# A change to a kernel

A Trainium2 kernel in raw Bass. Each change is traced through the code before it is run; then its result is given, and at the end why.

## The inputs

From the reference program:

~~~python
D_MODEL = 1024
BATCH = 1
SEQ = 128
DEPTH = 2
DEC_BATCH = 1
DEC_SEQ = 256
PAST_LEN = 128
GRID_W = 64
N_MIXERS = 2
N_SSD_LAYERS = (DEPTH + 1) // 2
N_GDN_LAYERS = DEPTH // 2
SSD_D_INNER = 2 * D_MODEL
SSD_HEADDIM = 64
SSD_HEADS = SSD_D_INNER // SSD_HEADDIM
SSD_GROUPS = 8
SSD_STATE = 128
SSD_CONV = 3
SSD_CHUNK = 128
SSD_XBC = SSD_D_INNER + 2 * SSD_GROUPS * SSD_STATE
SSD_IN = SSD_D_INNER + SSD_XBC + 2 * SSD_HEADS
GDN_K_HEADS = 8
GDN_V_HEADS = 16
GDN_HEAD_K = 128
GDN_HEAD_V = 128
GDN_QK = GDN_K_HEADS * GDN_HEAD_K
GDN_V = GDN_V_HEADS * GDN_HEAD_V
GDN_QKV = 2 * GDN_QK + GDN_V
GDN_CONV = 3
GDN_CHUNK = 64
GDN_IN = GDN_QKV + GDN_V + 4 * GDN_V_HEADS
D_FF = 2816
FFN_CONV = 3
DEEPNORM_ALPHA = (2.0 * DEPTH) ** 0.25
DEEPNORM_BETA = (8.0 * DEPTH) ** -0.25
LN_EPS = 1e-5
RMS_EPS = 1e-6
kernel_name = 'bidir_ssd_gdn_prefix_dit_step'
~~~

The reference program's inputs, by name, type and shape:

~~~text
x_prompt: float32 [1, 128, 1024]
x_sample: float32 [1, 256, 1024]
state_ssd_fwd: float32 [1, 1, 32, 64, 128]
state_ssd_bwd: float32 [1, 1, 32, 64, 128]
state_gdn_fwd: float32 [1, 1, 16, 128, 128]
state_gdn_bwd: float32 [1, 1, 16, 128, 128]
c: float32 [1, 1024]
c_ctx: float32 [1024]
w_ada: float32 [2, 1024, 6144]
b_ada: float32 [2, 6144]
ln_g: float32 [2, 2, 1024]
ln_b: float32 [2, 2, 1024]
ssd_w_in: float32 [1, 1024, 6208]
ssd_conv_w: float32 [1, 3, 4096]
ssd_conv_b: float32 [1, 4096]
ssd_dt_bias: float32 [1, 2, 32]
ssd_a_log: float32 [1, 2, 32]
ssd_d: float32 [1, 32]
ssd_norm_w: float32 [1, 2048]
ssd_w_out: float32 [1, 2048, 1024]
gdn_w_in: float32 [1, 1024, 6208]
gdn_conv_w: float32 [1, 3, 4096]
gdn_dt_bias: float32 [1, 2, 16]
gdn_a_log: float32 [1, 2, 16]
gdn_norm_w: float32 [1, 128]
gdn_w_out: float32 [1, 2048, 1024]
ffn_w_up: float32 [2, 1024, 5632]
ffn_conv_w: float32 [2, 3, 3, 2816]
ffn_conv_b: float32 [2, 2816]
ffn_w_down: float32 [2, 2816, 1024]
~~~

## The kernel

This version passes the check below. Parts that the changes do not touch are left out, as marked.

~~~python
from contextlib import ExitStack
import concourse.bass as bass
from concourse import mybir
F32 = mybir.dt.float32
F32R = mybir.dt.float32r
BF16 = mybir.dt.bfloat16
ALU = mybir.AluOpType
ACT = mybir.ActivationFunctionType
AX_X = mybir.AxisListType.X
P = 128
DEPTH = 2
D = 1024
DT = D // P
TOK = 384
# ... lines 15 to 18 left out
N_IN = 49
CONV_T = 32
# ... lines 21 to 25 left out
KT_IN = DT
KT_DOWN = FF_T // 2
ADA_T = 6 * DT
# ... lines 29 to 31 left out
SSD_H, SSD_P, SSD_G = 32, 64, 8
GDN_H, GDN_KH = 16, 8
LEVELS = 7
RAW = 4
ADA_1 = 2 * DT
SPL = 2
VEC = {}
_at = 0
for _name, _n in (("b_ada", 2 * 48), ("ln_g", 2 * 2 * DT), ("ln_b", 2 * 2 * DT), ("conv_w", 2 * CONV_T * 3),
                  ("conv_b", 2 * CONV_T), ("dt_bias", 2), ("a_log", 2), ("d_skip", 16), ("ssd_norm", 16),
# ... lines 42 to 46 left out
class Idx:
    def __init__(self, base, i=None, step=0):
        self.base, self.i, self.step = base, i, step
    def __mul__(self, n):
        return Idx(self.base * n, self.i, self.step * n)
    def __add__(self, n):
        return Idx(self.base + n, self.i, self.step)
    @property
    def val(self):
        return self.base if self.i is None else self.i * self.step + self.base
    def mod(self, m):
        assert self.i is None or self.step % m == 0
        return self.base % m
    def div(self, m):
        assert self.i is None or self.step % m == 0
        return Idx(self.base // m, self.i, self.step // m)
def steps(eng, lo, hi, body):
    n = (hi - lo) // 4
    if n > 1:
        with eng.Fori(0, n) as i:
            for k in range(4):
                body(Idx(lo + k, i, 4))
        lo += 4 * n
    for k in range(lo, hi):
        body(Idx(k))
class Phase:
    def __init__(self, name, kind, n, kt, src, raw0, own0):
        self.name, self.kind, self.n, self.kt, self.src = name, kind, n, kt, src
        self.raw0, self.own0 = raw0, own0
def trunk(nc, io):
    ctx = ExitStack()
    with ctx:
        def sem(name):
            return ctx.enter_context(nc.semaphore(name))
# ... lines 81 to 87 left out
        def put(name, shape, dt, at=None):
            where = top[0] if at is None else at
            if at is None:
# ... lines 91 to 96 left out
        ada = put("ada", [P, 2, 48, 2], F32)
        raw = put("raw", [P, RAW, KT_DOWN * P], F32)
        xr = put("xr", [P, DT, TOK], F32)
        ZW = 2 * ADA_1 - 2
# ... lines 101 to 105 left out
        whi = put("whi", [P, SPL, KT_DOWN * P], F32R)
        wlo = put("wlo", [P, SPL, KT_DOWN * P], F32R)
# ... lines 108 to 114 left out
        proj = put("proj", [P, 48, TOK], F32, at=proj0)
        conv_out = proj[:, 0:CONV_T, :]
        gate = proj[:, CONV_T:48, :]
# ... lines 118 to 127 left out
            a, b = VEC[name]
            return vec[:, a:b]
        eps = v("eps")
        ident, ones = mask("ident"), mask("ones")
        cond = v("cond").rearrange("p (k c) -> p k c", c=2)
# ... lines 133 to 142 stand in the diff
                ("gdn_out", "split", N_OUT, KT_IN, io["w_out"][1]),
                ("up1", "split", 2 * FF_T, KT_IN, io["w_up"][1]), ("down1", "split", N_DOWN, KT_DOWN, io["w_down"][1])):
            order.append(Phase(name, kind, n, kt, src, raw_n, own_n[kind]))
            raw_n += n
            own_n[kind] += n
        phase = {p.name: p for p in order}
        consts_in, x_in = sem("consts_in"), sem("x_in")
        raw_in = [sem(f"raw_in{s}") for s in range(RAW)]
        ada_used = sem("ada_used")
        hi_ready = sem("hi_ready")
        lo_ready = sem("lo_ready")
        blk_done = sem("blk_done")
# ... lines 155 to 161 left out
        conv_silu = sem("conv_silu")
        gate_done = sem("gate_done")
# ... lines 164 to 174 left out
        dt_abs, dt_exp, dt_one, dt_ln, dt_rows, dt_tr, dt_tok, dt_cum, dt_dec, dt_last, dt_ch = (
            sem(x) for x in ("dt_abs", "dt_exp", "dt_one", "dt_ln", "dt_rows", "dt_tr", "dt_tok", "dt_cum", "dt_dec",
                             "dt_last", "dt_ch"))
        out_done = sem("out_done")
        def used(b):
# ... lines 180 to 197 stand in the diff
            act.wait_ge(blk_done, (s + 1).val)
            act.activation(whi[:, s.mod(SPL), 0:p.kt * P], raw[:, b.mod(RAW), 0:p.kt * P], ACT.Copy).then_inc(hi_ready, 1)
        def split_lo(pool, p):
            def one(j):
                b, s = j + p.raw0, j + p.own0
                pool.wait_ge(hi_ready, (s + 1).val)
                pool.tensor_tensor(wlo[:, s.mod(SPL), 0:p.kt * P], raw[:, b.mod(RAW), 0:p.kt * P],
                                   whi[:, s.mod(SPL), 0:p.kt * P].bitcast(F32), ALU.subtract).then_inc(lo_ready, 1)
            steps(pool, 0, p.n, one)
        def multiply(pe, p, lo, hi, q, rhi, rlo, free, free0, banks):
            pe.sem_inc(free, banks)
            def one(j):
                s, t, half = j + p.own0, j.div(q), j.base % q
                pe.wait_ge(lo_ready, (s + 1).val)
                if half == 0:
                    pe.wait_ge(free, (t + (free0 + 1 - lo)).val)
                out = ps[:, t.mod(banks), 0:TOK]
                for k in range(p.kt):
                    a = whi[:, s.mod(SPL), k * P:(k + 1) * P]
                    b = wlo[:, s.mod(SPL), k * P:(k + 1) * P]
                    r = half * p.kt + k
                    pe.matmul(out, a, rhi[:, r, :], start=(r == 0), stop=False)
                    pe.matmul(out, a, rlo[:, r, :], start=False, stop=False)
                    mm = pe.matmul(out, b, rhi[:, r, :], start=False, stop=(r == q * p.kt - 1))
                mm.then_inc(blk_done, 1)
            steps(pe, lo, hi, one)
        def tile_done(eng, p, t, q=1):
            eng.wait_ge(blk_done, ((t + 1) * q + (p.own0 + SPL)).val)
        def staggered(eng, p, split, runs):
            for k in range(2):
                split(Idx(k))
            for lo, hi, evacuate in runs:
# ... lines 230 to 233 left out
                if ahead > lo:
                    steps(eng, lo, ahead, both)
                for k in range(max(lo, ahead), hi):
                    evacuate(Idx(k))
# ... lines 238 to 240 left out
        ada_flat = ada[:, :, :, :].rearrange("p l n c -> p (l n) c")
        arow = put("arow", [P, P], F32)
        def ada_block(pe, b, bank, k, n):
            pe.wait_ge(raw_in[b.mod(RAW)], ((b.div(RAW) + 1) * 16).val)
            for t in range(DT):
                mm = pe.matmul(ps[0:2 * n, bank, 0:P], scond[:, t, ZW - 2 * k:ZW - 2 * k + 2 * n],
                               raw[:, b.mod(RAW), t * P:(t + 1) * P],
                               start=(k == 0 and t == 0), stop=(k == n - 1 and t == DT - 1))
            mm.then_inc(ada_used, 1)
        def ada_columns(pe, n, bank):
            pe.matmul(ps[:, bank, 0:2 * n], arow[0:2 * n, :], ident[0:2 * n, 0:2 * n], start=True, stop=True).then_inc(ada_tr, 1)
        def ada_bias(dve, bank, first, n):
            return dve.tensor_tensor(ada_flat[:, bass.ds(first, n), :],
                                     ps[:, bank, 0:2 * n].rearrange("p (n c) -> p n c", c=2),
                                     v("b_ada")[:, bass.ds(first, n)].unsqueeze(2).to_broadcast([P, n, 2]), ALU.add)
        def ada_scale(dve, lay, part):
            w = ada[:, lay, part * DT:(part + 1) * DT, :]
            return dve.tensor_scalar(w, w, 1.0, None, ALU.add)
        def ada_first_pe(pe):
            pe.wait_ge(cond_silu, 1)
            for j in range(ADA_1):
                ada_block(pe, Idx(j), 5, j, ADA_1)
            pe.wait_ge(ada_row, 1)
            ada_columns(pe, ADA_1, 5)
        def ada_rows(act, bank, n):
            act.activation(arow[0:2 * n, :], ps[0:2 * n, bank, 0:P], ACT.Copy).then_inc(ada_row, 1)
        def ada_first_act(act):
            act.wait_ge(ada_used, ADA_1)
            ada_rows(act, 5, ADA_1)
        def ada_first_dve(dve):
            dve.wait_ge(ada_tr, 1)
            ada_bias(dve, 5, 0, ADA_1).then_inc(ada_ready, 1)
            dve.wait_ge(ada_ready, 1)
            ada_scale(dve, 0, 1).then_inc(ada_ready, 1)
        ADA_STEPS = 2 + SSD_G + 3
        SEQS = ((0, P, 0), (P, TOK, 1))
        def modulate_hi(act, m):
            lay, part = m // 2, 3 * (m % 2)
            act.wait_ge(ada_ready, ADA_STEPS if m else 2)
            for t in range(DT):
                act.wait_ge(ln_x, DT * (m - 1) + t + 1) if m else (act.wait_ge(x_in, 16) if t == 0 else None)
                for a, b, c in SEQS:
                    i = act.activation(hhi[:, t, a:b], xr[:, t, a:b], ACT.Identity,
                                       bias=ada[:, lay, part * DT + t, c:c + 1],
                                       scale=ada[:, lay, (part + 1) * DT + t, c:c + 1])
                i.then_inc(h_hi, 1)
        def modulate_lo(dve, m):
            lay, part = m // 2, 3 * (m % 2)
            dve.wait_ge(ada_ready, ADA_STEPS if m else 2)
            for t in range(DT):
                dve.wait_ge(ln_x, DT * (m - 1) + t + 1) if m else (dve.wait_ge(x_in, 16) if t == 0 else None)
                for a, b, c in SEQS:
                    i = dve.tensor_scalar(hmod[:, t, a:b], xr[:, t, a:b], ada[:, lay, (part + 1) * DT + t, c:c + 1],
# ... lines 294 to 336 left out
        def in_act(act, lay):
# ... lines 338 to 340 left out
            def conv_centre(t):
                tile_done(act, p, t)
                act.wait_ge(conv_silu, (t + (32 * lay + 1)).val)
                act.activation(evac[:, t.mod(2), :], ps[:, t.mod(4), 0:TOK], ACT.Identity,
                               bias=cb[:, bass.ds(t.val, 1)], scale=cw[:, t.val, 1:2]).then_inc(centre, 1)
            def silu(t):
                act.wait_ge(conv_done, (t + (36 * lay + 4 + 1)).val)
                act.activation(proj[:, t.val, :], evac[:, t.mod(2), :], ACT.Silu).then_inc(conv_silu, 1)
# ... lines 349 to 351 left out
            def gate_tile(t):
                tile_done(act, p, t)
                act.activation(proj[:, t.val, :], ps[:, t.mod(4), 0:TOK], ACT.Silu).then_inc(gate_done, 1)
# ... lines 355 to 406 left out
        def up_act(act, lay):
# ... lines 408 to 410 left out
            def tile_centre(j):
# ... lines 412 to 414 left out
                act.activation(evac[:, t.mod(2), :], ps[:, j.mod(4), 0:TOK], ACT.Identity,
                               bias=fb[:, bass.ds(t.val, 1)], scale=fw[:, t.val, 4:5]).then_inc(f_centre, 1)
# ... lines 417 to 498 left out
        def decay_dve(dve, lay):
# ... lines 500 to 505 left out
            tile_done(dve, phase[("ssd_in", "gdn_in")[lay]], Idx(48))
# ... lines 507 to 531 left out
            if lay == 0:
                dve.tensor_tensor(wdt, dec_s[:, :, 64:128], tok_s[:, 0], ALU.mult).then_inc(dt_last, 1)
            else:
                dve.tensor_tensor(bec, dec_g[:, :, 0:32], tok_g[:, :, 32:64], ALU.mult).then_inc(dt_last, 1)
# ... lines 536 to 557 left out
        stg = tmp("stg", [P, 2, 4, TOK])
        s0 = tmp("s0", [P, 2, 2, 256])
# ... lines 560 to 571 left out
        st_sb = tmp("st_sb", [P, 2, 512])
        ADA_G = (2 * ADA_T - ADA_1) // SSD_G
        s_stg = [sem(f"s_stg{k}") for k in range(2)]
        s_out = [sem(f"s_out{k}") for k in range(2)]
        (s_a, s_xtok, s_gm, s_r, s_seg, s_exp, s_ge, s_xw, s_st, s_dec, s_new, s_stout, s_xdt, s_mm, s_yc, s_y,
         s_yt, s_vt, s_v) = (sem(x) for x in (
             "s_a", "s_xtok", "s_gm", "s_r", "s_seg", "s_exp", "s_ge", "s_xw", "s_st", "s_dec", "s_new", "s_stout",
             "s_xdt", "s_mm", "s_yc", "s_y", "s_yt", "s_vt", "s_v"))
        s_it = sem("s_it")
        def groups(eng, body):
            with eng.Fori(0, SSD_G // 2) as i:
                for b in range(2):
                    body(Idx(b, i, 2), lambda c, b=b, i=i: Idx(3 * b + c, i, 6), b)
        def tokens(c):
            return slice(c * P, (c + 1) * P)
        def heads(ap, n):
# ... lines 588 to 607 stand in the diff
                    act.wait_ge(s_a, (u(c) + 1).val)
                    act.wait_ge(s_xdt, (u(c) + 1).val)
                    act.wait_ge(s_st, (u(c) + 1).val)
                    act.activation(xtok[:, b, c, :], ps[:, c, 0:TOK], ACT.Copy).then_inc(s_xtok, 1)
                act.wait_ge(s_st, (u(0) + 7).val)
                act.wait_ge(s_out[b], (g.div(2) * 16 + 16).val)
                act.activation(st_sb[:, b, :], ps[:, 7, :], ACT.Copy).then_inc(s_stout, 1)
                for c in range(NCH):
# ... lines 616 to 633 stand in the diff
            pool.wait_ge(blk_done, phase["ssd_in"].own0 + N_IN + SPL)
            def group(g, u, b):
                def dt_a(c, d):
                    return tok_s[:, 1, c, bass.ds((g * 4 + 32 * d).val, 4)]
                def segments(c):
                    pool.wait_ge(s_seg, (u(c) + 1).val)
                    m = ("le", "ge")
                    for d in range(2):
                        i = pool.tensor_tensor(h4(seg_r[:, u(c).mod(2), d, :]),
                                               mask(m[d]).unsqueeze(1).to_broadcast([P, 4, P]), heads(dt_a(c, d), P), ALU.mult)
                    i.then_inc(s_r, 1)
                def x_dt(c):
                    pool.wait_ge(s_xtok, (u(c) + 4).val)
                    pool.wait_ge(s_mm, (u(c) + 1).val)
                    for d in range(2):
                        i = pool.tensor_tensor(h4(xdt[:, u(c).mod(2), d, :]), h4(xtok[:, b, c, 0:256]),
                                               heads(tok_s[:, 0, c, bass.ds((g * 4 + 32 * d).val, 4)], SSD_P), ALU.mult)
                    i.then_inc(s_xdt, 1)
                def weighted(c, d, k):
                    return pool.tensor_tensor(h4(xw[:, b, k, :]), h4(xtok[:, b, c, 0:256]),
                                              heads(wdt[:, c, bass.ds((g * 4 + 32 * d).val, 4)], SSD_P), ALU.mult)
                segments(0)
                for c in range(NCH):
                    pool.wait_ge(s_xtok, (u(c) + 4).val)
                    pool.wait_ge(s_st, (u(c) + 1).val)
                    if c == CTX:
                        weighted(c, 0, 0)
                    i = weighted(c, (1, 0, 1)[c], c + 1)
                    i.then_inc(s_xw, 1)
                pool.wait_ge(s_stg[b], (g.div(2) * 64 + 64).val)
                for d in range(2):
                    pool.wait_ge(s_new, (g * 2 + (d + 1)).val)
                    pool.tensor_tensor(h4(sdec[:, b, d, :]), h4(s0[:, b, d, :]),
                                       heads(dec_s[:, 1 + d, bass.ds((g * 4 + (128 + 32 * d)).val, 4)], SSD_P),
                                       ALU.mult).then_inc(s_dec, 1)
                x_dt(0)
                segments(1)
                x_dt(1)
                segments(2)
                x_dt(2)
            groups(pool, group)
        def ssd_pe(pe):
            for s, n in ((s_seg, 2), (s_mm, 2), (s_st, 6), (s_yt, 2)):
                pe.sem_inc(s, n)
            def group(g, u, b):
                pe.wait_ge(s_stg[b], (g.div(2) * 64 + 64).val)
                for c in range(NCH):
                    pe.wait_ge(s_xtok, (u(c) + 1).val)
                    pe.wait_ge(s_gm, (u(c) + 1).val)
                    for k in range(3):
                        pe.transpose(ps[:, c, k * P:(k + 1) * P], stg[:, b, k, tokens(c)], ident)
                    pe.matmul(ps[:, c, 3 * P:4 * P], stg[:, b, 2, tokens(c)], stg[:, b, 3, tokens(c)],
# ... lines 686 to 692 left out
                def outputs(c):
                    y = 5 + u(c).mod(2)
                    pe.wait_ge(s_v, (u(c) + 1).val)
# ... lines 696 to 698 left out
                    if c != CTX:
                        pe.wait_ge(s_new, (g * 2 + 6).val)
                        f, w = (s0[:, b, 0, :], s1[:, b, 1, :]) if c == LAT1 else (s1[:, b, 0, :], s0[:, b, 1, :])
                        pe.matmul(ps[:, 4, 0:256], stg[:, b, 3, tokens(c)], f, start=True, stop=True)
                        pe.matmul(ps[:, 4, 256:512], stg[:, b, 3, tokens(c)], w, start=True, stop=True)
# ... lines 704 to 711 left out
                        i = pe.transpose(ps[:, 5 + u(c).mod(2), 256 + k * P:256 + (k + 1) * P],
                                         ytok[:, u(c).mod(2), k * P:(k + 1) * P], ident)
                    i.then_inc(s_yt, 1)
                def ada_blocks(lo, hi):
                    if lo == 0:
# ... lines 717 to 723 stand in the diff
                for c in range(NCH):
                    pe.wait_ge(s_xw, (u(c) + 1).val)
                    if c == CTX:
                        pe.wait_ge(s_new, (g * 2 + 4).val)
                    if c == LAT1:
                        pe.wait_ge(s_stout, (g + 1).val)
# ... lines 730 to 747 left out
                ada_columns(pe, ADA_G, 3)
            groups(pe, group)
        def ssd_dve(dve):
            zg, dskip = gate, v("d_skip")
            def group(g, u, b):
# ... lines 753 to 765 left out
                def combine(c):
# ... lines 767 to 775 left out
                    for d in range(2):
                        i = dve.tensor_tensor(h4(inter[:, d * 256:(d + 1) * 256]), h4(ps[:, 4, d * 256:(d + 1) * 256]),
                                              heads(dec_s[:, c, bass.ds((g * 4 + 32 * d).val, 4)], SSD_P), ALU.mult)
# ... lines 779 to 783 left out
                def gated_out(c):
                    dve.wait_ge(s_yt, (u(c) + 3).val)
                    dve.wait_ge(s_v, (u(c) + 1).val)
                    for k in range(2):
                        i = dve.scalar_tensor_tensor(vtmp[:, u(c).mod(2), k, :], stg[:, b, k, tokens(c)], dskip[:, bass.ds((g * 2 + k).val, 1)],
# ... lines 789 to 791 left out
                    z = zg[:, bass.ds((g * 2).val, 2), tokens(c)]
                    dve.tensor_tensor(z, z, vtmp[:, u(c).mod(2)], ALU.mult).then_inc(s_v, 1)
# ... lines 794 to 808 left out
                ada_bias(dve, 3, (g * ADA_G + ADA_1).val, ADA_G).then_inc(ada_ready, 1)
            dve.wait_ge(gate_done, 20)
            groups(dve, group)
            dve.wait_ge(ada_ready, 2 + SSD_G)
            for lay, part in ((0, 4), (1, 1), (1, 4)):
                ada_scale(dve, lay, part).then_inc(ada_ready, 1)
        def rms_act(act):
# ... lines 816 to 819 left out
            act.wait_ge(s_v, 2 + 3 * SSD_G)
# ... lines 821 to 828 left out
        def mixer_hi(act, lay):
            def one(t):
                if lay == 0:
                    act.wait_ge(y_scaled, (t + 1).val)
                act.activation(yhi[:, t.val, :], gate[:, t.val, :], ACT.Copy).then_inc(y_hi, 1)
            steps(act, 0, 16, one)
        def mixer_lo(dve, lay):
# ... lines 836 to 841 left out
            def one(t):
                if lay == 0:
                    dve.scalar_tensor_tensor(gate[:, t.val, :], gate[:, t.val, :], nw[:, bass.ds(t.val, 1)], rstd,
                                             ALU.mult, ALU.mult).then_inc(y_scaled, 1)
# ... lines 846 to 855 left out
        l_sq, l_mm, l_std, l_inv, l_done = (sem(x) for x in ("l_sq", "l_mm", "l_std", "l_inv", "l_done"))
        def l2_act(act):
            def square(t):
                act.wait_ge(l_mm, (t + 1).val)
                act.activation(evac[:, t.mod(2) + 6, :], proj[:, t.val, :], ACT.Square).then_inc(l_sq, 1)
# ... lines 861 to 868 left out
            act.wait_ge(conv_silu, 2 + 2 * CONV_T)
            square(Idx(0))
            for lo, hi, f in ((0, 8, q_root), (8, 15, k_root)):
# ... lines 872 to 874 left out
                steps(act, lo, hi, both)
            k_root(Idx(15))
        def l2_pe(pe):
            pe.sem_inc(l_mm, 2)
            def one(t):
                pe.wait_ge(l_sq, (t + 1).val)
                pe.wait_ge(l_std, (t + 1).val)
                pe.matmul(ps[:, 4 + t.mod(2), 0:TOK], ones, evac[:, t.mod(2) + 6, :], start=True, stop=True).then_inc(l_mm, 1)
            steps(pe, 0, 16, one)
        def l2_dve(dve):
            def one(t):
                dve.wait_ge(l_std, (t + 3).val)
                dve.wait_ge(l_done, (t + 1).val)
                dve.reciprocal(evac[:, t.mod(2) + 2, :], evac[:, t.mod(2) + 4, :]).then_inc(l_inv, 1)
                dve.wait_ge(l_inv, (t + 3).val)
                dve.tensor_tensor(proj[:, t.val, :], proj[:, t.val, :], evac[:, t.mod(2) + 2, :], ALU.mult).then_inc(l_done, 1)
            steps(dve, 0, 16, one)
        st[0] = scratch0
        stq = tmp("stq", [P, 4, TOK])
# ... lines 894 to 905 left out
        stv = put("stv", [P, 4, TOK], F32, at=O_at)
# ... lines 907 to 914 left out
        S0 = put("S0", [P, 2, 512], F32, at=V_at)
# ... lines 916 to 918 left out
        (g_r, g_kkq, g_kk, g_seg, g_e, g_et, g_vt, g_vtok, g_ke, g_n, g_qk, g_off, g_w1, g_u0, g_t0, g_rst, g_v1, g_ut,
         g_u, g_t, g_bv, g_kt, g_ktok, g_tr, g_ks, g_rr, g_vn, g_vd, g_st, g_sd, g_s1, g_so, g_om, g_ss, g_rs, g_on,
         g_yt, g_v, g_c, g_sum, g_sq, g_stg, g_s0, g_sout, lev_in, lev_ready) = (sem(x) for x in (
             "g_r g_kkq g_kk g_seg g_e g_et g_vt g_vtok g_ke g_n g_qk g_off g_w1 g_u0 g_t0 g_rst g_v1 g_ut g_u g_t g_bv "
             "g_kt g_ktok g_tr g_ks g_rr g_vn g_vd g_st g_sd g_s1 g_so g_om g_ss g_rs g_on g_yt g_v g_c g_sum g_sq g_stg g_s0 "
             "g_sout lev_in lev_ready").split())
# ... lines 925 to 927 left out
        SLOT = (2, 3, 0, 1, 0, 1)
        def turns(eng, body):
            with eng.Fori(0, HG) as i:
                body(i, lambda k, n: Idx(k, i, n))
        class Chain:
            def __init__(self, eng, s, i, per_turn):
                self.eng, self.s, self.i, self.per, self.n = eng, s, i, per_turn, 0
            def __call__(self, ins):
                self.n += 1
                ins.then_inc(self.s, 1)
                self.eng.wait_ge(self.s, self.i * self.per + self.n)
# ... lines 939 to 942 left out
        def col(t, c, first, d, i):
            return t[:, c, bass.ds(i * 4 + (first + GDN_H * d), 4)]
        def half(ap, l, odd):
            return ap.rearrange("p n (b t s) -> p n b t s", t=2, s=1 << l)[:, :, :, odd, :]
        def half1(ap, l, odd):
# ... lines 948 to 963 stand in the diff
                    act.wait_ge(g_n, (u + 1).val)
                    act.wait_ge(g_et, (u + 1).val)
                    act.activation(ge[:, :], ps[:, 7, :], ACT.Exp).then_inc(g_e, 1)
                    act.wait_ge(g_vt, (u + 1).val)
                    act.activation(vtok[:, c, :], ps[:, 2 * c + 1, :], ACT.Copy).then_inc(g_vtok, 1)
                for l in range(1, LEVELS):
                    for c in range(NCH):
                        act.wait_ge(g_ut, at(3 * (l - 1) + c + 1, 18).val)
                        for d in range(2):
                            a = act.activation(half(U[:, c, 4 * d:4 * d + 4, :], l, 1 - d),
                                               packed(ps[:, 2 * c + 1, 256 * d:256 * d + 256], l), ACT.Copy)
                        a.then_inc(g_u, 1)
                        if l < LEVELS - 1:
                            for d in range(2):
# ... lines 978 to 984 stand in the diff
                act.activation(ktok[:, 2, :], ps[:, 7, 0:256], ACT.Copy).then_inc(g_ktok, 1)
                def solved(q):
                    act.wait_ge(g_tr, at(q + 1, 6).val)
                    act.activation(vn[:, q, :], ps[:, (0, 1, 4, 5, 4, 5)[q], :], ACT.Copy).then_inc(g_vn, 1)
                def state_out(q):
                    act.wait_ge(g_st, at(q + 1, 4).val)
                    act.activation(rhs[:, SLOT[q], :], ps[:, 6 + q, :], ACT.Copy).then_inc(g_so, 1)
                for q in range(4):
# ... lines 993 to 1001 stand in the diff
            act.wait_ge(g_v, 1 + 3 * HG)
            act.wait_ge(g_sout, 16 + 32 * HG)
        def gdn_pool(pool):
            pool.wait_ge(lev_ready, 1)
            def turn(i, at):
                pool.wait_ge(g_stg, at(48, 48).val)
                pool.wait_ge(g_vn, at(1, 6).val)
                for c in range(NCH):
                    pool.wait_ge(g_seg, at(c + 1, 3).val)
                    for d, m in enumerate(("gt", "lt")):
                        a = pool.tensor_tensor(h4(gr[:, d, :]), mask(m).unsqueeze(1).to_broadcast([P, 4, P]),
                                               heads4(col(tok_g, c, 0, d, i)), ALU.mult)
                    a.then_inc(g_r, 1)
                def off(l, c):
                    for d in range(2):
                        a = pool.tensor_tensor(Noff[:, c, 4 * d:4 * d + 4, :], N[:, c, 4 * d:4 * d + 4, :],
                                               level[:, d, l, :].unsqueeze(1).to_broadcast([P, 4, P]), ALU.mult)
                    a.then_inc(g_off, 1)
                for c in range(NCH):
                    pool.wait_ge(g_vt, at(3, 3).val)
                    pool.wait_ge(g_n, at(c + 2, 3).val)
                    off(0, c)
                for c in range(NCH):
                    pool.wait_ge(g_off, at(c + 1, 21).val)
                    for d in range(2):
                        a = pool.tensor_tensor(T[:, c, 4 * d:4 * d + 4, :], Noff[:, c, 4 * d:4 * d + 4, :],
                                               ident.unsqueeze(1).to_broadcast([P, 4, P]), ALU.add)
                    a.then_inc(g_t0, 1)
                for l in range(1, LEVELS):
                    for c in range(NCH):
                        pool.wait_ge(g_w1, at(3 * (l - 1) + c + 1, 21).val)
                        if l == 1:
                            pool.wait_ge(g_t0, at(c + 1, 3).val)
                        off(l, c)
                pool.wait_ge(g_off, at(21, 21).val)
                for q, (c, d) in enumerate(TASKS):
                    pool.wait_ge(g_vtok, at(c + 1, 3).val)
                    pool.tensor_tensor(h4(bv[:, q, :]), h4(vtok[:, c, :]), heads4(col(tok_g, c, 32, d, i)),
                                       ALU.mult).then_inc(g_bv, 1)
                pool.wait_ge(g_s0, at(16, 16).val)
                for d in range(2):
                    pool.tensor_tensor(h4(S1[:, d, :]), h4(S0[:, d, :]), heads4(col(dec_g, 1 + d, 64, d, i)),
                                       ALU.mult).then_inc(g_sd, 1)
                for c in range(NCH):
                    pool.wait_ge(g_ss, at(c + 1, 3).val)
                    pool.tensor_tensor(ss[:, c, 2, :], ss[:, c, 1, :], eps[:, 3:4].to_broadcast([P, 4]), ALU.pow).then_inc(g_rs, 1)
            turns(pool, turn)
        def gdn_pe(pe):
            for s, n in ((g_seg, 1), (g_et, 1)):
                pe.sem_inc(s, n)
            def turn(i, at):
                pe.wait_ge(g_stg, at(48, 48).val)
                pe.wait_ge(g_v, at(1, 3).val)
                for c in range(NCH):
                    tk = tokens(c)
                    pe.wait_ge(g_kk, at(c + 1, 3).val)
                    for k in range(2):
                        mm = pe.matmul(ps[:, 6, k * 256:(k + 1) * 256].rearrange("p (t n) -> p t n", t=2),
                                       stq[:, k, tk], stq[:, k:k + 3:2, tk], start=True, stop=True)
# ... lines 1061 to 1065 left out
                    for h in range(4):
                        mm = pe.transpose(ps[:, 2 * c + 1, h * P:(h + 1) * P], stv[:, h, tk], ident)
# ... lines 1068 to 1079 left out
                for l in range(1, LEVELS):
# ... lines 1081 to 1094 left out
                    for c in range(NCH):
# ... lines 1096 to 1107 left out
                        mm.then_inc(g_ut, 1)
# ... lines 1109 to 1148 left out
                def back(c):
                    pe.wait_ge(g_on, at(c + 1, 3).val)
                    pe.wait_ge(g_v, at(c + 1, 3).val)
# ... lines 1152 to 1158 left out
                pe.wait_ge(g_s0, at(16, 16).val)
# ... lines 1160 to 1167 left out
                for q in (2, 3):
                    pe.wait_ge(g_so, at(q - 1, 2).val)
# ... lines 1170 to 1185 left out
        def gdn_dve(dve):
            nw = v("gdn_norm")
            def turn(i, at):
# ... lines 1189 to 1223 left out
                for l in range(1, LEVELS):
                    for c in range(NCH):
# ... lines 1226 to 1228 left out
                        else:
                            dve.wait_ge(g_ut, at(3 * (l - 2) + c + 1, 18).val)
# ... lines 1231 to 1241 left out
                def right_side(q):
# ... lines 1243 to 1245 left out
                    r = rhs[:, SLOT[q], :]
# ... lines 1247 to 1280 left out
                def gated_out(c):
                    dve.wait_ge(g_yt, at(c + 1, 3).val)
                    z = gate[:, bass.ds(i * 4, 4), tokens(c)]
                    dve.scalar_tensor_tensor(z, h4(ps[:, 7, :]), nw[:, 0:1], z, ALU.mult, ALU.mult).then_inc(g_v, 1)
# ... lines 1285 to 1304 left out
            turns(dve, turn)
        block = ctx.enter_context(nc.Block())
        @block.sync
        def _(sp):
            sp.dma_start(vec[:], io["vec"]).then_inc(consts_in, 16)
# ... lines 1310 to 1317 stand in the diff
            for b in range(2):
                sp.wait_ge(s_out[b], 16 * (SSD_G // 2 + 1))
        @block.gpsimd
        def _(pool):
            for lay in range(DEPTH):
                split_lo(pool, phase[("ssd_in", "gdn_in")[lay]])
                (ssd_pool, gdn_pool)[lay](pool)
                for name in (("ssd_out", "gdn_out")[lay], f"up{lay}", f"down{lay}"):
                    split_lo(pool, phase[name])
        @block.scalar
        def _(act):
            act.sem_inc(g_hi, 2)
            for s, n in ((s_xtok, 3), (s_exp, 1), (conv_silu, 2), (f_silu, 2), (l_std, 2), (g_e, 1), (g_vn, 1),
                         (g_sout, 16)):
# ... lines 1332 to 1338 left out
            for lay in range(DEPTH):
# ... lines 1340 to 1349 left out
                back_act(act, ("ssd_out", "gdn_out")[lay], 2 * lay)
# ... lines 1351 to 1355 left out
        @block.tensor
        def _(pe):
            pe.sem_inc(blk_done, SPL)
            pe.wait_ge(consts_in, 32)
            for lay in range(DEPTH):
# ... lines 1361 to 1371 left out
                back_pe(pe, ("ssd_out", "gdn_out")[lay], 2 * lay, yhi, ylo)
# ... lines 1373 to 1378 left out
        @block.vector
        def _(dve):
            dve.memset(scond[:, :, :], 0.0).then_inc(cond_zero, 1)
            for s, n in ((resid, 2), (s_gm, 3), (s_ge, 2), (s_xdt, 6), (s_new, 4), (s_yc, 1), (s_v, 2),
                         (s_out[0], 16), (s_out[1], 16),
                         (l_inv, 2), (l_done, 2), (g_kk, 1), (g_n, 1), (g_v, 1)):
# ... lines 1385 to 1404 left out
def layouts(q):
    import numpy as np
    f = {k: np.asarray(a) for k, a in q.items()}
    def cols(a):
        a = a.reshape(a.shape[:-1] + (-1, P))
        return np.moveaxis(a, -1, 0)
    def blocks(w, kt, q):
        w = np.pad(w, ((0, 0), (0, -w.shape[1] % P)))
        m = w.shape[1] // P
        w = w.reshape(q, kt, P, m, P)
        return np.ascontiguousarray(w.transpose(3, 0, 2, 1, 4)).reshape(m * q, P, kt * P)
    vec = np.zeros((P, NVEC), np.float32)
# ... lines 1417 to 1423 left out
    cw = np.stack([f["ssd_conv_w"][0], f["gdn_conv_w"][0]])
    fill("conv_w", cols(cw).transpose(0, 1, 3, 2))
    cb = np.zeros((2, CONV_T * P), np.float32)
    cb[0] = f["ssd_conv_b"][0]
    fill("conv_b", cols(cb))
    for name, s, g in (("dt_bias", "ssd_dt_bias", "gdn_dt_bias"), ("a_log", "ssd_a_log", "gdn_a_log")):
        a = np.zeros((P, 2), np.float32)
# ... lines 1431 to 1433 left out
    fill("d_skip", cols(np.repeat(f["ssd_d"][0], SSD_P)))
# ... lines 1435 to 1438 left out
    fill("cond", cols(np.stack([f["c_ctx"], f["c"][0]])).transpose(0, 2, 1))
    vec[:, VEC["eps"][0]:VEC["eps"][1]] = np.array([LN_EPS, RMS_EPS, P * RMS_EPS, -0.5], np.float32)
    p, n = np.arange(P)[:, None], np.arange(P)[None, :]
    masks = np.stack([p == n, p <= n, p >= n, p > n, p < n, p >= 0 * n], 1).astype(np.float32)
    lev = np.zeros((P, 2, LEVELS, P), np.float32)
# ... lines 1444 to 1448 left out
    x = np.concatenate([f["x_prompt"][0], f["x_sample"][0]], 0)
    sin, gin = f["ssd_w_in"][0], f["gdn_w_in"][0]
    sin = np.concatenate([sin[:, 2048:6144], sin[:, :2048], sin[:, 6144:]], 1)
    up = []
    for w in f["ffn_w_up"]:
        a = blocks(w, KT_IN, 1)
        up.append(np.stack([a[:FF_T], a[FF_T:]], 1).reshape(2 * FF_T, P, KT_IN * P))
    s_ssd = np.stack([f["state_ssd_fwd"][0, 0], f["state_ssd_bwd"][0, 0]])
    s_ssd = s_ssd.reshape(2, SSD_G, 256, P).transpose(1, 3, 0, 2)
    s_gdn = np.stack([f["state_gdn_fwd"][0, 0], f["state_gdn_bwd"][0, 0]])
    s_gdn = s_gdn.reshape(2, 4, 4, P, P).transpose(1, 3, 0, 2, 4)
# ... lines 1460 to 1466 stand in the diff
        "w_down0": blocks(f["ffn_w_down"][0], KT_DOWN, 2), "w_down1": blocks(f["ffn_w_down"][1], KT_DOWN, 2),
    }
    return {k: np.ascontiguousarray(a) for k, a in out.items()}
def kernel(**inputs):
    import numpy as np
    import concourse.bacc as bacc
    from concourse.bass_utils import run_bass_kernel_spmd as run
    nc = bacc.Bacc("TRN2", target_bir_lowering=False, num_devices=1)
    arrays, dram = {}, {}
# ... lines 1476 to 1482 stand in the diff
    trunk(nc, dram)
    r = run(nc, [arrays], core_ids=[0]).results[0]
    y = r["y_out"].transpose(2, 1, 0).reshape(TOK, D)
    s = r["o_ssd_out"].transpose(2, 0, 3, 1).reshape(2, 1, 1, SSD_H, SSD_P, P)
    g = r["o_gdn_out"].reshape(4, P, 2, 4, P).transpose(2, 0, 3, 1, 4).reshape(2, 1, 1, GDN_H, P, P)
    got = (y[None, :P], y[None, P:], s[0], s[1], g[0], g[1])
    return tuple(np.ascontiguousarray(a) for a in got)
~~~

## The check

Each version is built for the chip and then run in the instruction-level simulator with its race detector on. The run must end, and the outputs must be finite and agree with the reference within bounds. A version can fail by a data race, a semaphore race, a deadlock, NaN or inf, wrong values, a read of memory that it has not written, or a refusal by the build. The simulator fills memory that was never written with NaN and refuses most reads of bytes that still belong to an earlier tile.

## Change 1, to the kernel above

~~~diff
--- before.py
+++ after.py
@@ -133,10 +133,9 @@
         ps = ctx.enter_context(nc.psum_tensor("ps", [P, 8, 512], F32))
         order, raw_n, own_n = [], 0, {"ada": 0, "split": 0}
         for name, kind, n, kt, src in (
-                ("ada_first", "ada", ADA_1, KT_IN, io["w_ada"][0]),
+                ("ada_first", "ada", ADA_1, KT_IN, io["w_ada"][0:ADA_1]),
                 ("ssd_in", "split", N_IN, KT_IN, io["w_in"][0]),
-                ("ada_rest0", "ada", ADA_T - ADA_1, KT_IN, io["w_ada"][0][ADA_1:ADA_T]),
-                ("ada_rest1", "ada", ADA_T, KT_IN, io["w_ada"][1]),
+                ("ada_rest", "ada", 2 * ADA_T - ADA_1, KT_IN, io["w_ada"][ADA_1:2 * ADA_T]),
                 ("ssd_out", "split", N_OUT, KT_IN, io["w_out"][0]),
                 ("up0", "split", 2 * FF_T, KT_IN, io["w_up"][0]), ("down0", "split", N_DOWN, KT_DOWN, io["w_down"][0]),
                 ("gdn_in", "split", N_IN, KT_IN, io["w_in"][1]),
@@ -180,18 +179,22 @@
             for p in order:
                 if p.raw0 <= b < p.raw0 + p.n:
                     return (ada_used if p.kind == "ada" else lo_ready), p.own0 + b - p.raw0
+        def load_block(sp, p, j):
+            b = j + p.raw0
+            if j.i is not None or j.base >= RAW:
+                sp.wait_ge(ada_used if p.kind == "ada" else lo_ready, (j + (p.own0 - RAW + 1)).val)
+            elif b.base >= RAW:
+                s, count = used(b.base - RAW)
+                sp.wait_ge(s, count + 1)
+            sp.dma_start(raw[:, b.mod(RAW), 0:p.kt * P], p.src[j.val]).then_inc(raw_in[b.mod(RAW)], 16)
         def load_weights(sp, p):
-            def one(j):
-                b = j + p.raw0
-                if j.base >= RAW:
-                    sp.wait_ge(ada_used if p.kind == "ada" else lo_ready, (j + (p.own0 - RAW + 1)).val)
-                elif b.base >= RAW:
-                    s, count = used(b.base - RAW)
-                    sp.wait_ge(s, count + 1)
-                sp.dma_start(raw[:, b.mod(RAW), 0:p.kt * P], p.src[j.val]).then_inc(raw_in[b.mod(RAW)], 16)
+            load_first(sp, p)
+            load_rest(sp, p)
+        def load_first(sp, p):
             for k in range(RAW):
-                one(Idx(k))
-            steps(sp, RAW, p.n, one)
+                load_block(sp, p, Idx(k))
+        def load_rest(sp, p):
+            steps(sp, RAW, p.n, lambda j: load_block(sp, p, j))
         def split_hi(act, p, j):
             b, s = j + p.raw0, j + p.own0
             act.wait_ge(raw_in[b.mod(RAW)], ((b.div(RAW) + 1) * 16).val)
@@ -588,20 +591,39 @@
             return ap.unsqueeze(2).to_broadcast([P, 4, n])
         def h4(ap):
             return ap.rearrange("p (h n) -> p h n", h=4)
+        def stage(eng, g, b):
+            gg = g.val % SSD_G
+            eng.dma_start(stg[:, b, 0:2, :], proj[:, bass.ds(gg * 2, 2), :]).then_inc(s_stg[b], 16)
+            eng.dma_start(stg[:, b, 2, :], proj[:, gg + 16, :]).then_inc(s_stg[b], 16)
+            eng.dma_start(stg[:, b, 3, :], proj[:, gg + 24, :]).then_inc(s_stg[b], 16)
+            eng.dma_start(s0[:, b, :, :], io["s_ssd"][gg]).then_inc(s_stg[b], 16)
+        def ssd_sp(sp):
+            p = phase["ada_rest"]
+            sp.wait_ge(lo_ready, phase["ssd_in"].n)
+            def group(g, u, b):
+                def block(n):
+                    load_block(sp, p, Idx(ADA_G * b + n, g.i, 2 * ADA_G))
+                for n in range(4):
+                    block(n)
+                if b == 0:
+                    sp.wait_ge(conv_silu, 2 + CONV_T)
+                    sp.wait_ge(blk_done, phase["ssd_in"].own0 + N_IN + SPL)
+                    sp.wait_ge(dt_last, 1)
+                sp.wait_ge(s_v, (u(0) + 2).val)
+                stage(sp, g + 1, 1 - b)
+                block(4)
+                block(5)
+                sp.wait_ge(s_stout, (g + 1).val)
+                sp.dma_start(io["o_ssd"][g.val], st_sb[:, b, :].rearrange("p (d n) -> p d n", d=2)).then_inc(s_out[b], 16)
+                for n in range(6, ADA_G):
+                    block(n)
+            groups(sp, group)
         def ssd_act(act):
-            s0_in = io["s_ssd"]
-            def stage(g, b):
-                gg = (g if isinstance(g, int) else g.val) % SSD_G
-                act.dma_start(stg[:, b, 0:2, :], proj[:, bass.ds(gg * 2, 2), :]).then_inc(s_stg[b], 16)
-                act.dma_start(stg[:, b, 2, :], proj[:, gg + 16, :]).then_inc(s_stg[b], 16)
-                act.dma_start(stg[:, b, 3, :], proj[:, gg + 24, :]).then_inc(s_stg[b], 16)
-                act.dma_start(s0[:, b, :, :], s0_in[gg]).then_inc(s_stg[b], 16)
             act.wait_ge(conv_silu, 2 + CONV_T)
             act.wait_ge(blk_done, phase["ssd_in"].own0 + N_IN + SPL)
             act.wait_ge(dt_dec, 1)
             act.wait_ge(dt_last, 1)
-            stage(0, 0)
-            stage(1, 1)
+            stage(act, Idx(0), 0)
             def group(g, u, b):
                 act.wait_ge(s_stg[b], (g.div(2) * 64 + 64).val)
                 for c in range(NCH):
@@ -616,18 +638,12 @@
                     act.wait_ge(s_seg, (u(c) + 3).val)
                     act.wait_ge(s_ge, (u(c) + 1).val)
                     act.activation(e_s[:, u(c).mod(2), :], ps[:, 3, :], ACT.Exp).then_inc(s_exp, 1)
-                    if c == 0:
-                        act.wait_ge(s_stout, (g + 1).val)
-                        act.dma_start(io["o_ssd"][g.val], st_sb[:, b, :].rearrange("p (d n) -> p d n", d=2))\
-                           .then_inc(s_out[b], 16)
                 act.wait_ge(ada_used, (g * ADA_G + (ADA_1 + ADA_G)).val)
                 act.wait_ge(ada_tr, (g + 1).val)
                 ada_rows(act, 0, ADA_G)
-                act.wait_ge(s_v, (u(2) + 3).val)
-                stage(g + 2, b)
             groups(act, group)
             for b in range(2):
-                act.wait_ge(s_stg[b], 64 * (SSD_G // 2 + 1))
+                act.wait_ge(s_stg[b], 64 * (SSD_G // 2 + 1 - b))
                 act.wait_ge(s_out[b], 16 * (SSD_G // 2 + 1))
         def ssd_pool(pool):
             pool.wait_ge(dt_last, 1)
@@ -717,7 +733,7 @@
                         pe.wait_ge(s_gm, (u(0) + 4).val)
                     for n in range(lo, hi):
                         ada_block(pe, Idx(ada0 + ADA_G * b + n, g.i, 2 * ADA_G), 0, n, ADA_G)
-                ada0 = phase["ada_rest0"].raw0
+                ada0 = phase["ada_rest"].raw0
                 pe.wait_ge(ada_ready, (g + 2).val)
                 segment(0)
                 ada_blocks(0, 3)
@@ -948,16 +964,28 @@
             return ap.rearrange("p (b t s) -> p b t s", t=2, s=1 << l)[:, :, odd, :]
         def packed(ap, l):
             return ap.rearrange("p (n b s) -> p n b s", n=4, s=1 << l)
+        def gdn_sp(sp):
+            sp.wait_ge(dt_last, 2)
+            sp.wait_ge(l_done, 2 + 16)
+            sp.wait_ge(gate_done, 40)
+            def turn(i, at):
+                sp.wait_ge(g_v, at(1, 3).val)
+                sp.wait_ge(g_sout, at(16, 32).val)
+                sp.dma_start(stq[:, 0:2, :], proj[:, bass.ds(i * 2 + 8, 2), :]).then_inc(g_stg, 16)
+                sp.dma_start(stq[:, 2:4, :], proj[:, bass.ds(i * 2, 2), :]).then_inc(g_stg, 16)
+                sp.dma_start(stv[:, :, :], proj[:, bass.ds(i * 4 + 16, 4), :]).then_inc(g_stg, 16)
+                sp.wait_ge(g_ut, at(18, 18).val)
+                sp.dma_start(S0[:, :, :], io["s_gdn"][i]).then_inc(g_s0, 16)
+                for q in range(2):
+                    sp.wait_ge(g_so, at(q + 1, 2).val)
+                    sp.dma_start(io["o_gdn"][i][:, q, :], rhs[:, SLOT[q], :]).then_inc(g_sout, 16)
+            turns(sp, turn)
         def gdn_act(act):
             act.wait_ge(dt_last, 2)
             act.wait_ge(l_done, 2 + 16)
             act.wait_ge(gate_done, 40)
             def turn(i, at):
                 act.wait_ge(g_v, at(1, 3).val)
-                act.wait_ge(g_sout, at(16, 32).val)
-                act.dma_start(stq[:, 0:2, :], proj[:, bass.ds(i * 2 + 8, 2), :]).then_inc(g_stg, 16)
-                act.dma_start(stq[:, 2:4, :], proj[:, bass.ds(i * 2, 2), :]).then_inc(g_stg, 16)
-                act.dma_start(stv[:, :, :], proj[:, bass.ds(i * 4 + 16, 4), :]).then_inc(g_stg, 16)
                 for c in range(NCH):
                     u = at(c, 3)
                     act.wait_ge(g_seg, (u + 2).val)
@@ -978,7 +1006,6 @@
                                 a = act.activation(half(T[:, c, 4 * d:4 * d + 4, :], l, d),
                                                    packed(ps[:, 2 * c, 256 * d:256 * d + 256], l), ACT.Copy)
                             a.then_inc(g_t, 1)
-                act.dma_start(S0[:, :, :], io["s_gdn"][i]).then_inc(g_s0, 16)
                 act.wait_ge(g_kt, at(1, 2).val)
                 act.activation(ktok[:, 0:2, :], ps[:, 6, :].rearrange("p (c n) -> p c n", c=2), ACT.Copy)
                 act.wait_ge(g_kt, at(2, 2).val)
@@ -993,9 +1020,6 @@
                     solved(q)
                 for q in range(2):
                     state_out(q)
-                for q in range(2):
-                    act.wait_ge(g_so, at(q + 1, 2).val)
-                    act.dma_start(io["o_gdn"][i][:, q, :], rhs[:, SLOT[q], :]).then_inc(g_sout, 16)
                 solved(4)
                 solved(5)
             turns(act, turn)
@@ -1310,8 +1334,16 @@
             sp.dma_start(masks[:], io["masks"]).then_inc(consts_in, 16)
             sp.dma_start(lev32[:], io["level"]).then_inc(lev_in, 16)
             sp.dma_start(xr[:], io["x"]).then_inc(x_in, 16)
-            for p in order:
-                load_weights(sp, p)
+            for name in ("ada_first", "ssd_in"):
+                load_weights(sp, phase[name])
+            ssd_sp(sp)
+            for name in ("ssd_out", "up0", "down0", "gdn_in"):
+                load_weights(sp, phase[name])
+            load_first(sp, phase["gdn_out"])
+            gdn_sp(sp)
+            load_rest(sp, phase["gdn_out"])
+            for name in ("up1", "down1"):
+                load_weights(sp, phase[name])
             sp.wait_ge(ln_x, 2 * DEPTH * DT)
             sp.dma_start(io["y"], xr[:]).then_inc(out_done, 16)
             sp.wait_ge(out_done, 16)
@@ -1460,7 +1492,7 @@
     out = {
         "vec": vec, "masks": masks, "level": lev, "x": cols(x).transpose(0, 2, 1),
         "s_ssd": s_ssd, "s_gdn": s_gdn.reshape(4, P, 2, 512),
-        "w_ada0": blocks(f["w_ada"][0], KT_IN, 1), "w_ada1": blocks(f["w_ada"][1], KT_IN, 1),
+        "w_ada": np.concatenate([blocks(w, KT_IN, 1) for w in f["w_ada"]]),
         "w_in0": blocks(sin, KT_IN, 1), "w_in1": blocks(gin, KT_IN, 1),
         "w_out0": blocks(f["ssd_w_out"][0], KT_IN, 2), "w_out1": blocks(f["gdn_w_out"][0], KT_IN, 2),
         "w_up0": up[0], "w_up1": up[1],
@@ -1476,7 +1508,7 @@
     for name, a in layouts(inputs).items():
         arrays[name + "_in"] = a
         dram[name] = nc.dram_tensor(name + "_in", a.shape, F32, kind="ExternalInput").ap()
-    for k in ("w_ada", "w_in", "w_out", "w_up", "w_down"):
+    for k in ("w_in", "w_out", "w_up", "w_down"):
         dram[k] = [dram.pop(k + "0"), dram.pop(k + "1")]
     for name, shape in (("y", (P, DT, TOK)), ("o_ssd", (SSD_G, P, 2, 256)), ("o_gdn", (4, P, 2, 512))):
         dram[name] = nc.dram_tensor(name + "_out", shape, F32, kind="ExternalOutput").ap()
~~~

### Trace

1. Hunks in order.
- Phase table: `ada_rest0` and `ada_rest1` merge into `ada_rest`; `w_ada` is sliced.
- `load_weights` splits into `load_block`, `load_first` and `load_rest` (buffer `raw`; `ada_used`, `lo_ready`, `raw_in`).
- SSD: `stage` and the `o_ssd` store move from the scalar queue to `ssd_sp` (`stg`, `s0`, `st_sb`; `s_stg`, `s_out`, `s_stout`, `s_v`). The act end wait becomes `64 * (SSD_G // 2 + 1 - b)`.
- The phase that `ada0` reads is renamed.
- GDN: loads of `stq`, `stv`, `S0` and the `o_gdn` store move to `gdn_sp`, and the act wait on `g_sout` goes.
- The sync program order is rewritten, and the host arrays are joined.

2. Indices of the merged phase. ADA_1 = 16, ADA_T = 48, so `ada_rest` has 96 - 16 = 80 blocks against 32 + 48 before. Its raw0 is 16 + 49 = 65 and own0 is 16. The concatenated array has 96 blocks, so `w_ada[16:96]` gives layer 0 blocks 16 to 47 and then layer 1. `kernel` drops `w_ada` from the popped pairs, and `dram["w_ada"]` is made under that name. The numbering is unchanged.

3. Are the raw slots free when `ssd_sp` loads them? ADA_G = 80 / 8 = 10. `Idx(ADA_G * b + n, g.i, 2 * ADA_G)` has step 20, divisible by RAW, so `mod` passes its assertion. For j = 0 to 3 the wait is ada_used >= 13 to 16, true after the first phase; the slots still held ssd_in blocks, but `sp.wait_ge(lo_ready, phase["ssd_in"].n)` waits for all 49. For j = 4 the wait is 17, which is rest block 0 used. For j = 43 it is 56 = 16 + 40, block 39 used, same slot. For j = 79 it is 92, block 75 used. `j.i is not None` sends looped bases below 4 to this branch, so nothing is skipped.

4. `s_stg` counts. Act stages group 0 in slot 0; SP at g stages g + 1 in slot 1 - b. Slot 0 gets 1 + 4 batches (g = 1, 3, 5, 7, the last wrapping to group 0), 320; slot 1 gets 4, 256. The end waits are 64 * 5 and 64 * 4. In-loop waits are 64(i + 1): group 0 takes act's batch, group 1 SP's from g = 0, group 6 (i = 3) wants 256 and has had batches from act and g = 1, 3, 5. They agree. Two issuing queues share `s_stg[0]`, but SP's first batch there waits for s_v >= 5, which needs group 0 finished and so its batch consumed.

5. May staging overwrite live data? `sp.wait_ge(s_v, (u(0) + 2).val)` is 3g + 2. `s_v` starts at 2 and gains three per group, so groups up to g - 1 are done, and slot 1 - b was last read by g - 1. The old wait, `(u(2) + 3)` at group g - 1, is 3(g - 1) + 5, the same number. At g = 0 the `conv_silu`, `blk_done` and `dt_last` waits order slot 1 behind the projection.

6. Act no longer waits for the end of group g before g + 1. Can it overrun? `xtok` of slot b is rewritten two groups later, after that slot's `s_stg` batch, itself after group g is done. `e_s` has two slots and waits s_ge >= u + 1 with 2 seeded, so one per two units is released. `arow` waits `ada_tr` >= g + 1. `st_sb[b]` waits `s_out[b]` >= 16(i + 1), the store two groups back. PE also waits ada_ready >= g + 2 before `segment(0)` rewrites bank 3. No access relied on the removed wait alone among the printed lines.

7. Can the in-order sync queue block itself? In group g it loads blocks 0 to 3; block 3 needs all ten of g - 1 used, and those were all loaded earlier. Then the stage of g + 1 needs g - 1 complete. Blocks 4 and 5 need blocks 0 and 1 of g used. Then it waits s_stout >= g + 1, and act needs s_st >= 3g + 7, the first state of this group. PE reaches that after `ada_blocks(0, 3)`, which takes blocks 0 to 2, already loaded; the state loop follows on the next line. After that the sync queue frees blocks 6 to 9. Act's end-of-group `ada_used` wait of 10g + 26 is met once they land. Group 0 starts from act's own stage. No cycle appears.

8. The `o_ssd` store reads `st_sb[:, b, :]` after the `s_stout` increment that act attaches to the copy, and act waits the matching `s_out` before reuse. The total per slot is 16 + 64 = 80, as both end waits expect.

9. GDN counts. g_stg gains 48 per turn and the readers wait 48(i + 1). g_s0 gains 16. g_sout starts at 16 and gains 32: SP waits 16, 48, 80, 112, and act finally 144 with HG = 4.

10. Act lost its `g_sout` wait; may `state_out` overwrite `rhs` slots 2 and 3 while the previous store reads them? SP waits 16 + 32i before issuing the `stq` loads of turn i; PE waits g_stg for that turn, and act's `state_out` waits `g_st` from PE. The full completion count of the store therefore precedes the new copy; the Trainium skill's DMA page says that only the full increment shows the transfer complete, and the full one is waited for.

11. `S0` is put at `V_at`, whose tile is in left out lines. The load used to follow act's last wait on g_ut, at(18, 18); SP now waits the same number, so PE's reads up to there are finished. Act's last copies write `U` and, before the last level, `T`; `U` is needed afterwards, so an overlap with it would have broken the earlier version too. `stv` and `stq` wait g_v >= 1 + 3i as before. Before turn 0 SP has the three waits act had: `l_done` 18 closes act's roots through the vector engine, and `gate_done` and `dt_last` close the projection.

12. Sync order around GDN. `load_first(gdn_out)` needs the last four gdn_in blocks split, which pool does before `gdn_pool`. `load_rest` needs gdn_out blocks consumed, after GDN. Inside a turn, g_so comes from act after PE's states, which of SP's loads in the turn need only `stq`, `stv` and `S0`, already issued. No cycle.

13. Weighing: no counter disagrees, and every removed wait has a successor or a transitive one. The riskiest new access is the act write of `rhs` slots 2 and 3 against a store now issued by SP; `sp.wait_ge(g_sout, at(16, 32).val)` ahead of the `stq` loads closes it. The remaining doubt lies in unprinted aliases at `O_at` and `V_at`. The forecast is a pass.

Verdict before the run: it passes the check (chance of passing: 83 in 100).

### Result

The version passed the check.

## Why change 1 passed

A near version deadlocked:

~~~text
DeadlockException: Deadlock detected!
simulate(): machine quiescent with 40 timeline(s) still parked — deadlock:
  Core 0: PE waits for SP, SP waits for PE.
  The program has branches, so an instruction said to be still to come may never run.
  Core 0: PE is stuck at I-4357 (Matmult, kernel.py:249): raw_in1 (Sem103) is 336 and must be >= 352. SP I-251 (DMACopy, kernel.py:189) a
~~~

From that version to this one:

~~~diff
--- before.py
+++ after.py
@@ -600,9 +600,9 @@
         def ssd_sp(sp):
             p = phase["ada_rest"]
-            load_first(sp, p)
+            sp.wait_ge(lo_ready, phase["ssd_in"].n)
             def group(g, u, b):
                 def block(n):
                     load_block(sp, p, Idx(ADA_G * b + n, g.i, 2 * ADA_G))
-                for n in range(4, 8):
+                for n in range(4):
                     block(n)
                 if b == 0:
@@ -612,7 +612,9 @@
                 sp.wait_ge(s_v, (u(0) + 2).val)
                 stage(sp, g + 1, 1 - b)
+                block(4)
+                block(5)
                 sp.wait_ge(s_stout, (g + 1).val)
                 sp.dma_start(io["o_ssd"][g.val], st_sb[:, b, :].rearrange("p (d n) -> p d n", d=2)).then_inc(s_out[b], 16)
-                for n in (8, 9) if b else (8, 9, 10, 11, 12, 13):
+                for n in range(6, ADA_G):
                     block(n)
             groups(sp, group)
~~~

The fragile place is the sync queue's block list in `ssd_sp`, because PE consumes `raw` blocks in strict order. The kept version loads `range(4)`, then `block(4)`, `block(5)`, then `range(6, ADA_G)`: ten per group, twenty per pair, which matches the step of 20. So j = 0 to 79 are each loaded once.

The near version preloaded 0 to 3. Even groups then loaded 4 to 13. Odd groups loaded 14 to 17, then only `(8, 9)`, that is 18 and 19. The next pair began at 24, so 20 to 23 were never loaded.

The message fits. `raw_in1` at 336 is 21 loads, and 352 is the 22nd, raw index 85; with `raw0` 65 that is j = 20. PE waits for it in `ada_block`. SP is likely at block 24, whose wait is ada_used >= 37, and only 36 blocks were used; the message is cut before SP's values.

The added `lo_ready` wait replaces `load_first`'s check: looped indices take the `j.i is not None` branch, which tests only `ada_used`.

`block(4)` and `block(5)` before the `s_stout` wait need only blocks 0 and 1 of the group, and `ada_blocks(0, 3)` consumes those before the state loop. The deciding rule, that every block PE waits for must be issued in order, comes from the code.

On a chip. No chip run of this version is shown, and a pass in the simulator leaves that open.

The trace in hindsight. The forecast was right. Steps 3 and 7 decided it: the counts 17, 56 and 92 recount correctly, and step 7 ordered the loads, the `s_stout` wait and PE's `ada_blocks(0, 3)`. Neither wrote out that ten indices per group cover 0 to 79, the point where the near version failed.

Step 6 is false in "one per two units is released": with two seeded and a wait of u + 1, each `s_ge` increment admits one further unit. Its conclusion about two slots stands.

Steps 6 and 10 to 12 lean partly on left-out lines: the increments of `s_ge` and `g_st`, the tile at `V_at`, and what PE's states need. The pass settles for the simulator the doubt about aliases at `O_at` and `V_at`.

To carry over. When loads move into another engine's loop with a fixed step per trip, list the block indices of one full period and the start of the next, and check that each index the consumer waits for is issued exactly once, and before any wait of the producer that the consumer can satisfy only after using that index.
